# A change to a kernel

A Trainium2 kernel in raw Bass. Each change is traced through the code before it is run; then its result is given, and at the end why.

## The inputs

From the reference program:

~~~python
D_MODEL = 1024
BATCH = 1
SEQ = 512
DEPTH = 2
GRID_W = 64
CTX_LEN = 256
EPS = 1e-6
F_GROUPS = 4
F_GROUP_DIM = D_MODEL // 16
F_WIDTH = F_GROUPS * F_GROUP_DIM
M_HEADS = 4
M_HEAD_DIM = 3 * D_MODEL // 32
M_WIDTH = M_HEADS * M_HEAD_DIM
M_CHUNK = 64
K_CONV = 5
A_HEADS = 4
A_NOPE = 64
A_ROPE = 32
A_V = 3 * D_MODEL // 32
A_WIDTH = A_HEADS * A_V
Q_LORA = D_MODEL // 4
KV_LORA = D_MODEL // 8
Q_BLOCK = 128
ROPE_THETA = 10000.0
MLP_HIDDEN = 4 * D_MODEL
IN_WIDTHS = (F_WIDTH, M_WIDTH, M_WIDTH, M_WIDTH, M_WIDTH, 4 * M_HEADS, Q_LORA, KV_LORA, A_ROPE)
IN_WIDTH = F_WIDTH + 4 * M_WIDTH + 4 * M_HEADS + Q_LORA + KV_LORA + A_ROPE
MIX_WIDTH = F_WIDTH + M_WIDTH + A_WIDTH
HEAD_DIM = 64
A_Q_HEADS = 8
A_KV_HEADS = 2
B_GROUPS = ((128, 1), (512, 4), (2048, 16))
B_HEADS = 4
N_B = len(B_GROUPS)
D_FF = 4 * D_MODEL
A_Q_W = A_Q_HEADS * HEAD_DIM
A_KV_W = A_KV_HEADS * HEAD_DIM
B_W = B_HEADS * HEAD_DIM
IN_W = sum(IN_SIZES)
_drawn_inputs = setup_inputs
def setup_inputs(seed=0):
    out = dict(first_inputs(seed))
    for name, value in second_inputs(seed + 1).items():
        if name != "x":
            out[name + "_2"] = value
    return out
def setup_inputs(seed=0):
    import zlib
    import numpy as np
    out = dict(_drawn_inputs(seed))
    spreads = {}
    factors = {'g_norm1': 8.0,
     'g_norm2': 4.667,
     'g_mlstm': 8.0,
     'g_q_norm': 8.0,
     'g_kv_norm': 8.0,
     'g_final': 3.007,
     'g_mix_2': 4.308,
     'q_norm_a_2': 8.0,
     'k_norm_a_2': 8.0,
     'q_norm_b_2': 8.0,
     'k_norm_b_2': 8.0}
    for name, (base, spread) in spreads.items():
        noise = np.random.default_rng([zlib.crc32(name.encode()), seed]).standard_normal(out[name].shape)
        drawn = base * np.exp(spread * noise) if base else spread * noise
        out[name] = __import__('jax').numpy.asarray(drawn.astype(out[name].dtype))
    for name, factor in factors.items():
        out[name] = (out[name] * factor).astype(out[name].dtype)
    return out
~~~

## The kernel

This version passes the check below. Parts that the changes do not touch are left out, as marked.

~~~python
from contextlib import ExitStack, contextmanager
import concourse.bass as bass
from concourse import mybir
P = 128
D = 1024
KC = D // P
S = 512
C = 256
T_ALL = S + C
NT = S // P
NTC = T_ALL // P
EPS = 1e-6
MH, MD = 4, 96
NOPE, ROPE, AV = 64, 32, 96
FG = 64
HID = 4096
GRP = 512
# ... lines 18 to 20 left out
HEADW = 2 * QS * 2 + KS + VS
PCOLS = 128
# ... lines 23 to 31 stand in the diff
ACT = mybir.ActivationFunctionType
AX = mybir.AxisListType
class Tally:
    def __init__(self, engine, name, per_pass):
        self.e, self.name, self.per_pass = engine, name, per_pass
        self.count, self.frames, self.tile, self.path = {}, [], 0, ()
    def _value(self, key):
        value = self.count.get(key, 0)
        for i, per in self.frames:
# ... lines 41 to 43 left out
    def next(self, key, k=1):
        self.count[key] = self.count.get(key, 0) + k
        return self._value(key)
# ... lines 47 to 49 left out
    def loop(self, n, name):
        where = (self.name, *self.path, name)
        per = self.per_pass.get(where, {})
        start = dict(self.count)
        tile = self.tile
        with self.e.Fori(0, n) as i:
            self.frames.append((i, per))
            self.path = (*self.path, name)
            yield i
            self.path = self.path[:-1]
# ... lines 60 to 65 stand in the diff
def segments(n):
    return [(0, S)] if n == S else [(0, S), (S, n)]
def program(nc, io, per_pass):
    with ExitStack() as ctx:
        def sb(name, shape, dt=F32):
            return ctx.enter_context(nc.sbuf_tensor(name, shape, dt))
        def sem(name):
            return ctx.enter_context(nc.semaphore(name))
        x = sb("x", [P, KC, T_ALL])
        h_hi = sb("h_hi", [P, KC, T_ALL], F32R)
        h_lo = sb("h_lo", [P, KC, T_ALL], F32R)
# ... lines 77 to 79 left out
        w_lo = [sb(f"w_lo{i}", [P, TILE], F32R) for i in range(2)]
        raw = [sb(f"raw{i}", [P, TILE]) for i in range(2)]
        arena = sb("arena", [P, ARENA])
# ... lines 83 to 91 stand in the diff
        eps = sb("eps", [P, 1])
        small = sb("small", [P, 80])
        pp = [ctx.enter_context(nc.psum_tensor(f"pair{i}", [P, PAIR_COLS], F32)) for i in range(4)]
        H32, U32 = h_hi[:].bitcast(F32), u_hi[:].bitcast(F32)
# ... lines 96 to 98 left out
        def area(off, *shape, parts=P):
            n = 1
            for s in shape:
                n *= s
            assert off + n <= ARENA, (off, shape)
            v = arena[0:parts, off:off + n]
            if len(shape) == 2:
                v = v.rearrange("p (a b) -> p a b", b=shape[1])
            if len(shape) == 3:
                v = v.rearrange("p (a b c) -> p a b c", b=shape[1], c=shape[2])
            return v
# ... lines 110 to 112 left out
        tile_used = sem("tile_used")
        job_act = sem("job_for_act")
        job_dve = sem("job_for_dve")
        pair_free = [sem(f"pair_free{i}") for i in range(4)]
        phase = sem("phase_done")
        phase_seen = sem("phase_seen")
        own_act = sem("own_act")
# ... lines 120 to 126 stand in the diff
        act_pe = sem("act_pe")
        dve_act = sem("dve_act")
        dve_pe = sem("dve_pe")
# ... lines 130 to 137 left out
        sq_free = sem("square_free")
# ... lines 139 to 145 left out
        y_done = sem("y_scaled")
        yt_free = sem("y_transposed_free")
# ... lines 148 to 154 stand in the diff
        n_t = [area((4 + i) * T_ALL, T_ALL) for i in range(2)]
        n_f = [area((6 + i) * T_ALL, T_ALL) for i in range(2)]
        m_r = [area((8 + i) * T_ALL, T_ALL) for i in range(2)]
# ... lines 158 to 166 stand in the diff
        emc = area(984, NTC, 36)
        va = area(1200, NTC, MH, MD + 1)
# ... lines 169 to 299 left out
        S_PAIR = (1, 0, 1, 0, 1, 0)
        @block.sync
# ... lines 302 to 307 stand in the diff
                    sp.wait_ge(w_lo_done, t.next(w_lo_done))
                    sp.dma_start(raw[slot][:], io["wt"][i * 2 + slot]).then_inc(raw_in[slot], 16)
            for slot in range(2):
                sp.wait_ge(raw_in[slot], 16 * (n_tiles // 2))
            sp.wait_ge(phase, N_PHASES * 4)
            sp.dma_start(io["out"], x[:, :, 0:S]).then_inc(out_done, 16)
            sp.wait_ge(out_done, 16)
        @block.tensor
# ... lines 316 to 322 stand in the diff
                pe.wait_ge(phase, t.next(phase, 4))
                pe.sem_inc(phase_seen, 1)
            def take_pair(p):
                pe.wait_ge(pair_free[p], t.next(pair_free[p]))
            def pair_read(p):
                pe.wait_ge(pair_free[p], t.now(pair_free[p], 1))
# ... lines 329 to 335 left out
            def feature_job(w, kc, rows, c0, m, width, rhs, n, p, signal, k_wait=None):
                take_pair(p)
                for k in range(kc):
                    if k_wait:
                        k_wait(k)
                    for i, (a, b) in enumerate(passes(w, rhs)):
                        for lo, hi in segments(n):
                            mm = pe.matmul(pp[p][0:m, lo:hi], a[0:rows, k * width + c0:k * width + c0 + m],
                                           b[0:rows, k, lo:hi], start=(k == 0 and i == 0),
                                           stop=(k == kc - 1 and i == 2))
                mm.then_inc(signal, 1)
            def plain_job(p, parts, signal):
                take_pair(p)
                for out, a, b, first, last in parts:
                    mm = pe.matmul(out, a, b, start=first, stop=last)
                mm.then_inc(signal, 1)
            U, H = (u_hi, u_lo), (h_hi, h_lo)
            def token_job(w, c0, m, width, toks, p, signal):
                take_pair(p)
                for at, tok in toks:
                    for k in range(KC):
                        for i, (a, b) in enumerate(passes(H, w)):
# ... lines 358 to 380 stand in the diff
                    w = tile()
                    if j == 0:
                        pair_read(0)
                        pair_read(1)
                    for c in range(per_tile):
# ... lines 386 to 410 stand in the diff
                nt = n // P
# ... lines 412 to 521 left out
            def mla(n):
# ... lines 523 to 537 left out
                for h in range(MH):
# ... lines 539 to 546 left out
                    for i in range(NTC):
                        at = i * AV if i < 3 else S + (i - 3) * AV
                        mm = pe.matmul(pp[1][:, at:at + AV], a_ckv[:, i * P:(i + 1) * P],
                                       a_hw[:, 4 * QS + KS:HEADW], start=True, stop=True)
                    mm.then_inc(job_act, 1)
                    pair_read(0)
                    pair_read(1)
                    pe.wait_ge(dve_pe, t.next(dve_pe))
# ... lines 555 to 579 stand in the diff
                for j in range(4):
                    rope_chunks(1, 1, P, True)
# ... lines 582 to 600 left out
            def gates():
# ... lines 602 to 607 left out
                for _ in range(4):
                    w = tile()
                    for c in range(2):
                        take_pair(c)
                        for out, ks in ((0, range(4)), (S, range(4, 6))):
                            for k in ks:
                                for i, (a, b) in enumerate(passes(w, (u6_hi, u6_lo))):
                                    mm = pe.matmul(pp[c][:, out:out + S], a[:, k * 256 + c * P:k * 256 + (c + 1) * P],
                                                   b[:, k, :], start=(k == ks[0] and i == 0),
                                                   stop=(k == ks[-1] and i == 2))
                        mm.then_inc(tile_used if c else job_dve, 1)
                barrier()
                for _ in range(4):
                    w = tile()
# ... lines 622 to 645 stand in the diff
            t = Tally(act, "act", per_pass)
            for p in range(4):
                act.sem_inc(pair_free[p], 1)
            def barrier():
                act.drain().then_inc(phase, 1)
                act.wait_ge(phase, t.next(phase, 4))
                act.sem_inc(phase_seen, 1)
            def finish(ins, *signals):
                ins.then_inc(own_act, 1)
                act.wait_ge(own_act, t.next(own_act))
                for s in signals:
                    act.sem_inc(s, 1)
            def split():
                slot = t.tile % 2
                t.tile += 1
                act.wait_ge(raw_in[slot], t.next(raw_in[slot], 16))
                act.wait_ge(tile_used, t.next("split"))
                act.activation(w_hi[slot][:], raw[slot][:], ACT.Copy).then_inc(w_hi_done, 1)
            def job(last=False):
                if last:
                    act.wait_ge(tile_used, t.now("split", 1))
                else:
                    act.wait_ge(job_act, t.next(job_act))
            def rsqrt_mean(out, psum, width, p, to=act_dve):
# ... lines 670 to 704 stand in the diff
                            job(last=c == 1)
# ... lines 706 to 716 stand in the diff
                    act.activation(f_pf[:, c, 0:n], pp[c][:, 0:n], ACT.Copy).then_inc(pair_free[c], 1)
                for c in range(2):
                    job()
                    act.activation(u_hi[:, c, 0:n], pp[c][:, 0:n], ACT.Copy).then_inc(act_dve, 1)
# ... lines 721 to 797 left out
            def mla(n, layer):
# ... lines 799 to 815 left out
                for h in range(MH):
                    job()
                    act.activation(a_kt[0:64, :], pp[0][0:64, 0:T_ALL], ACT.Copy).then_inc(pair_free[0], 1)
                    job()
                    act.activation(a_vh[:, 0:3, :].rearrange("p a b -> p (a b)"), pp[1][:, 0:288], ACT.Copy)
                    act.activation(a_vh[:, 3:6, :].rearrange("p a b -> p (a b)"), pp[1][:, S:S + 288], ACT.Copy)\
                       .then_inc(pair_free[1], 1)
# ... lines 823 to 830 stand in the diff
                        split()
                    job(last=closes and i % per_tile == per_tile - 1)
                    act.wait_ge(rope_done, t.next(rope_done) + (1 if count == 1 else 0))
                    act.activation(r_qg[i % 2], pp[i % 2][:, 0:S], ACT.Copy,
                                   scale=prm[:, col + i:col + i + 1]).then_inc(act_pool, 1)
                    act.activation(r_sq[i % 2], pp[i % 2][:, 0:S], ACT.Square).then_inc(pair_free[i % 2], 1)
                product(0)
                for i in range(count):
                    if i + 1 < count:
                        product(i + 1)
# ... lines 841 to 847 stand in the diff
                    job(last=i == 1)
                    act.activation(g_va[:, 2 * i:2 * i + 2, :].rearrange("p a b -> p (a b)"), pp[i][:, 0:256], ACT.Copy)\
                       .then_inc(pair_free[i], 1)
# ... lines 851 to 866 left out
            def gates():
# ... lines 868 to 875 left out
                for i in range(4):
                    split()
                    for c in range(2):
# ... lines 879 to 910 stand in the diff
            t = Tally(dve, "dve", per_pass)
            dve.sem_inc(w_lo_done, 2)
            dve.sem_inc(sq_free, 2)
            dve.sem_inc(decay_free, 2)
            dve.sem_inc(num_free, 1)
            dve.sem_inc(yt_free, 1)
            dve.sem_inc(rope_done, 2)
            def barrier():
                dve.drain().then_inc(phase, 1)
                dve.wait_ge(phase, t.next(phase, 4))
                dve.sem_inc(phase_seen, 1)
            def finish(ins, *signals):
                ins.then_inc(own_dve, 1)
                dve.wait_ge(own_dve, t.next(own_dve))
                for s in signals:
                    dve.sem_inc(s, 1)
            def split():
                slot = t.tile % 2
                t.tile += 1
                t.next("split")
                dve.wait_ge(w_hi_done, t.next(w_hi_done))
                dve.tensor_tensor(w_lo[slot][:], raw[slot][:], w_hi[slot][:].bitcast(F32), ALU.subtract)\
                   .then_inc(w_lo_done, 1)
            def job(last=False):
                if last:
                    dve.wait_ge(tile_used, t.now("split", 1))
                else:
# ... lines 938 to 998 stand in the diff
                            dve.wait_ge(hid_hi, t.next(hid_hi))
                            dve.wait_ge(hid_full, t.next(hid_full) + 2)
                            dve.tensor_tensor(u_lo[:, 2 * half + c, 0:n], m_f[c][:, 0:n], U32[:, 2 * half + c, 0:n],
                                              ALU.subtract).then_inc(hid_lo, 1)
                    for half in range(2):
# ... lines 1004 to 1012 stand in the diff
                    dve.tensor_copy(f_v[:, i, :], pp[i % 2][:, 0:512]).then_inc(pair_free[i % 2], 1)
                for c in range(2):
                    heard()
                    dve.tensor_tensor(u_lo[:, c, 0:n], pp[c][:, 0:n], U32[:, c, 0:n], ALU.subtract)\
                       .then_inc(pair_free[c], 1)
                out_proj(n, 1, 8)
            def mlstm(n):
# ... lines 1020 to 1026 left out
                F, B_ = slice(0, 32), slice(32, 36)
# ... lines 1028 to 1138 left out
                        dve.tensor_scalar(nbc[:, c:c + 1], mxc[:, c:c + 1], -u["scale"], None, ALU.mult)\
# ... lines 1140 to 1151 left out
            def mla(n):
# ... lines 1153 to 1172 left out
                for h in range(MH):
# ... lines 1174 to 1176 left out
                    dve.tensor_tensor(a_t1, pp[0][0:96, 0:S], a_cos, ALU.mult).then_inc(pair_free[0], 1)
                    job()
# ... lines 1179 to 1185 stand in the diff
                    if (i + 1) % per_tile == 0 and i + 1 < count:
                        split()
                    job()
                    finish(dve.tensor_tensor(r_tm[i % 2], pp[3][:, 0:S], b_sin, ALU.mult), pair_free[3])
                    dve.wait_ge(pool_dve, t.next(pool_dve))
                    finish(dve.tensor_tensor(r_tm[i % 2], r_tm[i % 2], r_qc, ALU.add))
# ... lines 1192 to 1198 stand in the diff
                    attend(pair_units("gqa"), gqa_dest(j))
# ... lines 1200 to 1207 left out
            def gates():
# ... lines 1209 to 1217 left out
                for i in range(4):
                    split()
                    for c in range(2):
# ... lines 1221 to 1227 left out
                        dve.tensor_tensor(h_lo[:, j, 0:S], a, H32[:, j, 0:S], ALU.subtract)
                barrier()
                for i in range(4):
# ... lines 1231 to 1259 stand in the diff
            t = Tally(pool, "pool", per_pass)
            pool.sem_inc(hid_full, 2)
            pool.sem_inc(hid_lo, 2)
            def barrier():
# ... lines 1264 to 1277 stand in the diff
            def mlstm(n):
# ... lines 1279 to 1282 left out
                for a in range(2):
                    pool.memset(pad[a][:, 0:2], 0.0)
                    pool.memset(pad[a][:, 258:260], 0.0)
                    ins = pool.memset(pad[a][:, 772:774], 0.0)
                ins.then_inc(pool_dve, 1)
                for h in range(MH):
# ... lines 1289 to 1293 left out
                    for j in range(NTC):
# ... lines 1295 to 1297 left out
                        for d in range(2):
                            diag = spans(j, d, ctx_q)[1]
                            sign = 1 if d == 0 else -1
                            ins = pool.affine_select(out=dec[d][j % 2][:, diag:diag + P], in_=negm_b[d][:, diag:diag + P],
# ... lines 1302 to 1304 left out
            def rope_chunks(count, slots):
                for i in range(count):
                    pool.wait_ge(act_pool, t.next(act_pool))
                    pool.wait_ge(rope_done, t.next(rope_done) + 1)
                    pool.tensor_tensor(r_qc, r_qg[i % slots], b_cos, ALU.mult).then_inc(pool_dve, 1)
            pool.memset(ones[:], 1.0)
            pool.memset(eps[:], EPS)
# ... lines 1312 to 1329 stand in the diff
                pool.wait_ge(const_in["dilated"], t.next("dilated", 32))
                rope_chunks(12, 2)
# ... lines 1332 to 1339 stand in the diff
    k = w.shape[0] // rows
    t = np.zeros((P, TILE), w.dtype)
    t[:rows, :k * w.shape[1]] = w.reshape(k, rows, -1).transpose(1, 0, 2).reshape(rows, -1)
# ... lines 1343 to 1353 left out
    tiles = []
# ... lines 1355 to 1418 left out
    f4 = np.float32
# ... lines 1420 to 1435 left out
    fconst = np.concatenate(parts + [fb], 1).astype(f4)
# ... lines 1437 to 1448 left out
        (np.concatenate([np.cos(v) for v in (a16[0], a16[0], a16[1], a16[1])]),
         np.concatenate([-np.sin(a16[0]), np.sin(a16[0]), -np.sin(a16[1]), np.sin(a16[1])]),
         np.arange(64).reshape(2, 2, 16)[:, ::-1].reshape(-1)),
# ... lines 1452 to 1456 left out
        for half in range(2):
# ... lines 1458 to 1466 left out
    return dict(fconst=fconst, mrope=mrope, brope=brope, mask=mask.reshape(P, -1), ident=np.eye(P, dtype=f4))
B_COLS = 2 * P + 2 * S
def _pack(a):
    import numpy as np
    f4 = np.float32
    out = _constants()
    out["wt"] = _weights(a)
    def cols(v):
        return v.reshape(-1, P).T
    x = np.concatenate([a["x"][0], a["ctx"][0]], 0)
    out["xt"] = np.ascontiguousarray(x.T.reshape(KC, P, T_ALL).transpose(1, 0, 2).reshape(P, -1))
# ... lines 1478 to 1484 stand in the diff
        i = l % 2
        b, w = (a["b_mod"], a["w_mod"]) if first else (a["b_ada_2"], a["w_ada_2"])
        g1, g2 = (a["g_norm1"], a["g_norm2"]) if first else (a["g_mix_2"], a["g_mlp_2"])
        c0, c1 = (a["c"][0], a["c_ctx"]) if first else (a["c_2"][0], a["c_2"][0])
        prm[l, :, PB:PB + 48] = cols(b[i])
# ... lines 1490 to 1496 stand in the diff
            bg = a["b_gates"][i].reshape(2, 2, MH)
            for d in range(2):
                prm[l, 32 * d:32 * d + MH, PBI] = bg[d, 0]
# ... lines 1500 to 1508 left out
        else:
            prm[l, :, PQA] = np.tile(a["q_norm_a_2"][i], 2)
            prm[l, :, PKA] = np.tile(a["k_norm_a_2"][i], 2)
# ... lines 1512 to 1518 stand in the diff
    io = {k: nc.dram_tensor(f"in_{k}_dram", v.shape, F32, kind="ExternalInput").ap() for k, v in arrays.items()}
    io["out"] = nc.dram_tensor("out_dram", _OUT, F32, kind="ExternalOutput").ap()
# ... lines 1521 to 1533 left out
~~~

## The check

Each version is built for the chip and then run in the instruction-level simulator with its race detector on. The run must end, and the outputs must be finite and agree with the reference within bounds. A version can fail by a data race, a semaphore race, a deadlock, NaN or inf, wrong values, a read of memory that it has not written, or a refusal by the build. The simulator fills memory that was never written with NaN and refuses most reads of bytes that still belong to an earlier tile. The race detector takes semaphore waits and drains, with what follows from them, as order. Queue order serves between TensorE's matmuls and transposes, except in the row-tile case below; on another engine it does not order a compute instruction's write after an earlier compute instruction's read, whatever the distance. It also counts as data races, when nothing orders them, two engines on one PSUM bank and 32-partition quadrant, reads included; two matmuls from different row tiles of one tiling mode into one bank and quadrant; and two Pool instructions in which different Q7 cores both read or both write the same 16 partitions, the cores being counted from each operand's start partition. A wait on an engine's compute instruction covers its earlier compute instructions. Most reads of SBUF or PSUM bytes last written under another tensor's name are refused, padding included.

## Change 1, to the kernel above

~~~diff
--- before.py
+++ after.py
@@ -23,9 +23,10 @@
 NEG = -1e30
 PB, PG1, PG2, PGQ, PGKV, PBI, PBF, PCONV, PGM = 0, 48, 56, 64, 66, 67, 68, 69, 109
 PQA, PKA, PQB = 64, 65, 66
-MODT = 12
+MODT = 24
+MOD_FIRST, MOD_RING = 6, 3
 ARENA = 15360
-N_PHASES = 1 + 2 * 8 + 1 + 2 * 9 + 1
+N_PHASES = 2 + 2 * 5 + 1 + 2 * 5
 F32 = mybir.dt.float32
 F32R = mybir.dt.float32r
 ALU = mybir.AluOpType
@@ -60,6 +61,7 @@
             self.frames.pop()
         assert (self.tile - tile) % 2 == 0, where
         step = {k: v - start.get(k, 0) for k, v in self.count.items() if v != start.get(k, 0)}
+        assert per in ({}, step), where
         self.per_pass[where] = step
         for k, v in step.items():
             self.count[k] += (n - 1) * v
@@ -83,9 +85,7 @@
         ident = sb("ident", [P, P])
         ones = sb("ones", [P, P])
         prm = sb("prm", [P, PCOLS])
-        cvec = sb("cvec", [P, KC, 2])
-        cexp = sb("cexp", [P, KC, 2])
-        cact = sb("cact", [P, KC, 2])
+        cact = sb("cact", [P, 4, KC, 2])
         mod = sb("mod", [P, 48, 2])
         gain = sb("gain", [P, 2, KC, 2])
         gfin = sb("gfin", [P, KC])
@@ -120,7 +120,7 @@
         own_dve = sem("own_dve")
         own_pool = sem("own_pool")
         const_in = {n: sem(f"const_in_{n}") for n in ("start", "fourier", "mla", "gqa", "dilated", "prm")}
-        mod_in = [sem(f"mod_in{i}") for i in range(3)]
+        mod_in = [sem(f"mod_in{i}") for i in range(MOD_FIRST)]
         mod_used = sem("mod_used")
         act_dve = sem("act_dve")
         act_pool = sem("act_pool")
@@ -148,7 +148,13 @@
         head_w = sem("head_weights_in")
         out_done = sem("out_done")
         x_in = sem("x_in")
-        mod_tile = [area(i * KC * 512, KC, 512) for i in range(3)]
+        x_done = sem("x_chunk_final")
+        h_ready = sem("h_chunk_ready")
+        t_even = sem("x_scaled_even")
+        mod_first = [area(i * KC * 256, KC, 256) for i in range(MOD_FIRST)]
+        mod_ring = [area(12 * T_ALL + i * KC * 256, KC, 256) for i in range(MOD_RING)]
+        cvec = area(MOD_FIRST * KC * 256, 4, KC, 2)
+        cexp = area(MOD_FIRST * KC * 256 + 4 * KC * 2, 4, KC, 2)
         n_sq = [area(i * T_ALL, T_ALL) for i in range(2)]
         n_acc = area(2 * T_ALL, T_ALL)
         n_r = area(3 * T_ALL, T_ALL)
@@ -158,9 +164,9 @@
         m_f = [area((10 + i) * T_ALL, T_ALL) for i in range(2)]
         f_pf = area(0, 2, T_ALL)
         f_v = area(1536, NTC, 512)
-        f_c = area(4608, 2, NT, S)
-        f_cc = area(8704, 2, 2, C)
-        f_b = area(9728, 256)
+        f_c = area(8 * T_ALL, 2, NT, S)
+        f_cc = area(8 * T_ALL + 2 * NT * S, 2, 2, C)
+        f_b = area(8 * T_ALL + 2 * NT * S + 4 * C, 256)
         F_CONST = 2 * NT * S + 2 * 2 * C + 256
         g_negm = area(0, T_ALL, parts=36)
         ac = area(768, NTC, 36)
@@ -302,6 +308,13 @@
         def _(sp):
             t = Tally(sp, "sp", per_pass)
             sp.dma_start(x[:].rearrange("p a b -> p (a b)"), io["xt"]).then_inc(x_in, 16)
+            with t.loop(MODT // MOD_FIRST, "mod") as i:
+                for s in range(MOD_FIRST):
+                    used = t.next(mod_used)
+                    if s % 2 == 0:
+                        sp.wait_ge(mod_used, used)
+                        sp.dma_start(mod_first[s].rearrange("p a b -> p (a b)"), io["modw"][i * MOD_FIRST + s])\
+                          .then_inc(mod_in[s], 16)
             n_tiles = io["wt"].shape[0]
             with t.loop(n_tiles // 2, "tiles") as i:
                 for slot in range(2):
@@ -316,7 +329,7 @@
         def _(pe):
             t = Tally(pe, "pe", per_pass)
             pe.sem_inc(tile_used, 2)
-            pe.sem_inc(mod_used, 3)
+            pe.sem_inc(mod_used, MOD_FIRST)
             pe.sem_inc(pv_done, 2)
             def barrier():
                 pe.drain().then_inc(phase, 1)
@@ -358,23 +371,26 @@
                             mm = pe.matmul(pp[p][:, at:at + m], a[:, k, tok], b[:, k * width + c0:k * width + c0 + m],
                                            start=(k == 0 and i == 0), stop=(k == KC - 1 and i == 2))
                 mm.then_inc(signal, 1)
-            def mod_phase():
-                barrier()
+            def mod_products(layer, slots, i):
+                for s, w in enumerate(slots):
+                    pe.wait_ge(mod_in[s], t.next(mod_in[s], 16))
+                    for c in range(2):
+                        for k in range(KC):
+                            mm = pe.matmul(pp[3][:, bass.ds(i * (4 * len(slots)) + (S + s * 4 + c * 2), 2)],
+                                           w[:, k, c * P:(c + 1) * P], cact[:, layer, k, :],
+                                           start=(k == 0), stop=(k == KC - 1))
+                    mm.then_inc(mod_used, 1)
+            def first_mod():
                 pe.wait_ge(dve_pe, t.next(dve_pe))
                 pe.sem_inc(phase_seen, 1)
-                with t.loop(MODT // 3, "mod") as i:
-                    for s in range(3):
-                        pe.wait_ge(mod_in[s], t.next(mod_in[s], 16))
-                        for c in range(4):
-                            for k in range(KC):
-                                mm = pe.matmul(pp[3][:, bass.ds(i * 24 + (S + s * 8 + c * 2), 2)],
-                                               mod_tile[s][:, k, c * P:(c + 1) * P], cact[:, k, :],
-                                               start=(k == 0), stop=(k == KC - 1))
-                        mm.then_inc(mod_used, 1)
+                with t.loop(MODT // MOD_FIRST, "mod") as i:
+                    mod_products(0, mod_first, i)
             def norm(n):
                 barrier()
                 pe.wait_ge(dve_pe, t.next(dve_pe))
                 plain_job(0, [(pp[0][:, a:b], ones[:], n_acc[:, a:b], True, True) for a, b in segments(n)], job_act)
+            def h_wait(k):
+                pe.wait_ge(h_ready, t.next(h_ready))
             def out_proj(kc, rows, n, tiles, per_tile, c_wide):
                 j = 0
                 for _ in range(tiles):
@@ -386,25 +402,29 @@
                         feature_job(w, kc, rows, c * P, P, c_wide, U, n, j % 2,
                                     tile_used if c == per_tile - 1 else job_dve)
                         j += 1
-            def mlp_group(n):
-                for _ in range(2):
+            def mlp_group(n, layer, i, first_group):
+                for half in range(2):
                     w = tile()
                     for c in range(2):
-                        feature_job(w, KC, P, c * P, P, 256, H, n, c, tile_used if c else job_act)
+                        feature_job(w, KC, P, c * P, P, 256, H, n, c, tile_used if c else job_act,
+                                    h_wait if first_group and half == c == 0 else None)
                 for half in range(2):
                     w = tile()
                     for c in range(4):
                         first = (lambda k: pe.wait_ge(hid_lo, t.next(hid_lo) + 2)) if half == 0 and c == 0 else None
                         feature_job(w, 4, P, c * P, P, 512, U, n, c % 2, tile_used if c == 3 else job_dve, first)
-            def mlp(n):
-                barrier()
-                with t.loop(HID // GRP, "mlp"):
-                    mlp_group(n)
+                if layer < 3:
+                    mod_products(layer + 1, mod_ring, i)
+            def mlp(n, layer):
+                mlp_group(n, layer, 0, True)
+                with t.loop(HID // GRP - 2, f"mlp{layer}") as i:
+                    mlp_group(n, layer, i + 1, False)
+                mlp_group(n, layer, HID // GRP - 1, False)
             def fourier(n):
-                barrier()
                 w = tile()
                 for c in range(2):
-                    feature_job(w, KC, P, c * P, P, 256, H, n, c, tile_used if c else job_act)
+                    feature_job(w, KC, P, c * P, P, 256, H, n, c, tile_used if c else job_act,
+                                None if c else h_wait)
                 pair_read(0)
                 pair_read(1)
                 pe.wait_ge(const_in["fourier"], t.next("fourier", 16))
@@ -555,25 +575,26 @@
                     attend(head_units(n // P, a_qt, a_kt, a_vh, 96 ** -0.5, AV, True, a_p, a_pt, a_y))
                 pe.wait_ge(yt_free, t.now(yt_free, 1))
                 out_proj(MH, 96, n, 2, 4, 512)
-            def rope_chunks(count, per_tile, width, closes):
+            def rope_chunks(count, per_tile, width, closes, k_wait=None):
                 w = [None]
                 def product(i):
                     if i % per_tile == 0:
                         w[0] = tile()
                     last = closes and i % per_tile == per_tile - 1
-                    feature_job(w[0], KC, P, (i % per_tile) * P, P, width, H, S, i % 2, tile_used if last else job_act)
+                    feature_job(w[0], KC, P, (i % per_tile) * P, P, width, H, S, i % 2, tile_used if last else job_act,
+                                k_wait if i == 0 else None)
                 product(0)
                 for i in range(count):
                     if i + 1 < count:
                         product(i + 1)
                     pair_read(i % 2)
+                    if k_wait:
+                        pe.wait_ge(const_in["gqa"], t.next("gqa", 16))
                     plain_job(2, [(pp[2][:, 0:S], b_blk, r_sq[i % 2], True, True)], job_act)
                     plain_job(3, [(pp[3][:, 0:S], b_perm, r_qg[i % 2], True, True)], job_dve)
                 return w[0]
             def gqa():
-                barrier()
-                pe.wait_ge(const_in["gqa"], t.next("gqa", 16))
-                w = rope_chunks(1, 1, 256, False)
+                w = rope_chunks(1, 1, 256, False, h_wait)
                 for i in range(2):
                     toks = [(a * P, slice((2 * i + a) * P, (2 * i + a + 1) * P)) for a in range(2)]
                     token_job(w, P, P, 256, toks, i, tile_used if i else job_act)
@@ -622,24 +643,23 @@
                     for c in range(2):
                         feature_job(w, KC, P, c * P, P, 256, H, S, c, tile_used if c else job_dve)
             barrier()
+            first_mod()
             for layer in range(2):
                 n = T_ALL if layer == 0 else S
-                mod_phase()
                 norm(T_ALL)
                 fourier(n)
                 mlstm(n)
                 mla(n)
                 norm(n)
-                mlp(n)
+                mlp(n, layer)
             norm(S)
-            with t.loop(2, "layer"):
-                mod_phase()
+            for layer in range(2, 4):
                 norm(S)
                 gqa()
                 dilated()
                 gates()
                 norm(S)
-                mlp(S)
+                mlp(S, layer)
             barrier()
         @block.scalar
         def _(act):
@@ -670,35 +690,51 @@
                 finish(act.activation(out, psum, ACT.Ln, bias=eps[0:out.shape[0], 0:1], scale=1.0 / width),
                        *([pair_free[p]] if p is not None else []))
                 act.activation(out, out, ACT.Exp, scale=-0.5).then_inc(to, 1)
-            def mod_phase(layer):
-                barrier()
-                act.dma_start(prm[:], io["prm"][layer]).then_inc(const_in["prm"], 16)
-                act.dma_start(cvec[:].rearrange("p a b -> p (a b)"), io["cv"][layer]).then_inc(const_in["prm"], 16)
-                act.wait_ge(const_in["prm"], t.next("prm", 32))
-                act.activation(cexp[:], cvec[:], ACT.Exp, scale=-1.0).then_inc(act_dve, 1)
-                with t.loop(MODT // 3, "mod") as i:
-                    for s in range(3):
-                        act.wait_ge(mod_used, t.next(mod_used))
-                        act.dma_start(mod_tile[s].rearrange("p a b -> p (a b)"),
-                                      io["modw"][layer * MODT + (i * 3 + s)]).then_inc(mod_in[s], 16)
-            def norm(n, which=None):
-                barrier()
+            def load_mod(layer, slots, i, s):
+                act.dma_start(slots[s].rearrange("p a b -> p (a b)"),
+                              io["modw"][i * len(slots) + (layer * MODT + s)]).then_inc(mod_in[s], 16)
+            def first_mod():
+                act.dma_start(prm[:], io["prm"][0]).then_inc(const_in["prm"], 16)
+                act.wait_ge(const_in["start"], 48)
+                act.activation(cexp, cvec, ACT.Exp, scale=-1.0).then_inc(act_dve, 1)
+                with t.loop(MODT // MOD_FIRST, "mod") as i:
+                    for s in range(MOD_FIRST):
+                        used = t.next(mod_used)
+                        if s % 2:
+                            act.wait_ge(mod_used, used)
+                            load_mod(0, mod_first, i, s)
+            def square(j, n):
+                act.wait_ge(x_done, t.next(x_done))
+                act.wait_ge(sq_free, t.next(sq_free))
+                act.activation(n_sq[j % 2][:, 0:n], x[:, j, 0:n], ACT.Square).then_inc(act_dve, 1)
+            def norm(n, which=None, fresh=False, early=None):
+                if fresh:
+                    for j in range(KC):
+                        square(j, n)
+                barrier()
+                if early:
+                    early()
+                job()
+                if which is None:
+                    rsqrt_mean(n_r[:, 0:n], pp[0][:, 0:n], D, 0)
+                    return
+                finish(act.activation(n_r[:, 0:n], pp[0][:, 0:n], ACT.Ln, bias=eps[:, 0:1], scale=1.0 / D), pair_free[0])
+                finish(act.activation(n_r[:, 0:n], n_r[:, 0:n], ACT.Exp, scale=-0.5), act_dve, act_pool)
                 for j in range(KC):
-                    act.wait_ge(sq_free, t.next(sq_free))
-                    act.activation(n_sq[j % 2][:, 0:n], x[:, j, 0:n], ACT.Square).then_inc(act_dve, 1)
-                job()
-                rsqrt_mean(n_r[:, 0:n], pp[0][:, 0:n], D, 0)
-                if which is None:
-                    return
-                for j in range(KC):
-                    act.wait_ge(dve_act, t.next(dve_act))
+                    if j % 2:
+                        act.wait_ge(dve_act, t.next(dve_act))
+                    else:
+                        act.wait_ge(t_even, t.next(t_even))
                     for s, (a, b) in enumerate(segments(n)):
                         ins = act.activation(h_hi[:, j, a:b], n_t[j % 2][:, a:b], ACT.Identity,
                                              bias=mod[:, 24 * which + j, s:s + 1], scale=gain[:, which, j, s:s + 1])
                     ins.then_inc(act_dve, 1)
-            def mlp(n):
-                barrier()
-                with t.loop(HID // GRP, "mlp"):
+            def mlp(n, layer):
+                def group(i, last):
+                    if layer < 3:
+                        for s in range(MOD_RING):
+                            act.wait_ge(mod_used, t.next(mod_used) + MOD_FIRST - MOD_RING)
+                            load_mod(layer + 1, mod_ring, i, s)
                     for half in range(2):
                         split()
                         for c in range(2):
@@ -706,11 +742,20 @@
                             act.wait_ge(hid_full, t.next(hid_full))
                             finish(act.activation(m_r[c][:, 0:n], pp[c][:, 0:n], ACT.Relu), pair_free[c])
                             act.activation(u_hi[:, 2 * half + c, 0:n], m_r[c][:, 0:n], ACT.Square).then_inc(hid_hi, 1)
-                    split()
-                    split()
+                    for half in range(2):
+                        split()
+                        if last and layer < 3:
+                            for c in range(4):
+                                square(4 * half + c, n)
+                if layer < 3:
+                    act.dma_start(prm[:], io["prm"][layer + 1]).then_inc(const_in["prm"], 16)
+                group(0, False)
+                with t.loop(HID // GRP - 2, f"mlp{layer}") as i:
+                    group(i + 1, False)
+                group(HID // GRP - 1, True)
+            def fourier_constants():
+                act.dma_start(arena[:, 8 * T_ALL:8 * T_ALL + F_CONST], io["fconst"]).then_inc(const_in["fourier"], 16)
             def fourier(n):
-                barrier()
-                act.dma_start(arena[:, 4608:4608 + F_CONST], io["fconst"]).then_inc(const_in["fourier"], 16)
                 split()
                 for c in range(2):
                     job(last=c == 1)
@@ -823,8 +868,10 @@
                     if h + 1 < MH:
                         act.dma_start(a_hw, io["headw"][layer * MH + h + 1]).then_inc(head_w, 16)
                     attend(head_units(n // P, a_qt, a_kt, a_vh, 96 ** -0.5, AV, True, a_p, a_pt, a_y), mla_dest(h, n))
-                split()
-                split()
+                for i in range(2):
+                    split()
+                    for c in range(4):
+                        square(4 * i + c, n)
             def rope_chunks(count, per_tile, col, closes):
                 def product(i):
                     if i % per_tile == 0:
@@ -841,7 +888,6 @@
                     job()
                     rsqrt_mean(r_r[i % 2], pp[2][:, 0:S], 64, 2)
             def gqa():
-                barrier()
                 act.dma_start(arena[:, 0:B0], io["brope"][0]).then_inc(const_in["gqa"], 16)
                 rope_chunks(1, 1, PKA, False)
                 for i in range(2):
@@ -879,32 +925,33 @@
                         act.wait_ge(dve_act, t.next(dve_act))
                         act.activation(h_hi[:, 2 * i + c, 0:S], mx_f[2 * c], ACT.Copy).then_inc(act_dve, 1)
                 barrier()
-                for _ in range(4):
+                for i in range(4):
                     split()
+                    square(2 * i, S)
+                    square(2 * i + 1, S)
             act.dma_start(ident[:], io["ident"]).then_inc(const_in["start"], 16)
             act.dma_start(gfin[:], io["gfin"]).then_inc(const_in["start"], 16)
-            act.wait_ge(const_in["start"], 32)
+            act.dma_start(cvec.rearrange("p a b c -> p (a b c)"), io["cv"]).then_inc(const_in["start"], 16)
             act.wait_ge(x_in, 16)
+            barrier()
+            first_mod()
             split()
-            barrier()
             for layer in range(2):
                 n = T_ALL if layer == 0 else S
-                mod_phase(layer)
-                norm(T_ALL, 0)
+                norm(T_ALL, 0, fresh=layer == 0, early=fourier_constants)
                 fourier(n)
                 mlstm(n)
                 mla(n, layer)
                 norm(n, 1)
-                mlp(n)
+                mlp(n, layer)
             norm(S)
-            with t.loop(2, "layer") as layer:
-                mod_phase(layer + 2)
-                norm(S, 0)
+            for layer in range(2, 4):
+                norm(S, 0, fresh=layer == 2)
                 gqa()
                 dilated()
                 gates()
                 norm(S, 1)
-                mlp(S)
+                mlp(S, layer)
             barrier()
         @block.vector
         def _(dve):
@@ -938,61 +985,78 @@
                     dve.wait_ge(job_dve, t.next(job_dve))
             def heard(k=1):
                 dve.wait_ge(act_dve, t.next(act_dve, k))
-            def residual(j, n, p, which):
+            def residual(j, n, p, which, squares=False):
                 for s, (a, b) in enumerate(segments(n)):
                     ins = dve.scalar_tensor_tensor(x[:, j, a:b], pp[p][:, a:b], mod[:, 16 + 24 * which + j, s:s + 1],
                                                    x[:, j, a:b], ALU.mult, ALU.add)
-                ins.then_inc(pair_free[p], 1)
-            def out_proj(n, tiles, per_tile):
+                if not squares:
+                    ins.then_inc(pair_free[p], 1)
+                    return
+                finish(ins, pair_free[p], x_done)
+                if j:
+                    add_square(j - 1, n)
+                if j == KC - 1:
+                    add_square(j, n)
+            def add_square(j, n):
+                heard()
+                if j == 0:
+                    ins = dve.tensor_copy(n_acc[:, 0:n], n_sq[0][:, 0:n])
+                else:
+                    ins = dve.tensor_tensor(n_acc[:, 0:n], n_acc[:, 0:n], n_sq[j % 2][:, 0:n], ALU.add)
+                finish(ins, sq_free, *([dve_pe] if j == KC - 1 else []))
+            def out_proj(n, tiles, per_tile, squares=False):
                 j = 0
                 for _ in range(tiles):
                     split()
                     for c in range(per_tile):
                         job(last=c == per_tile - 1)
-                        residual(j, n, j % 2, 0)
+                        residual(j, n, j % 2, 0, squares)
                         j += 1
-            def mod_phase():
-                barrier()
+            def first_mod():
                 heard()
-                finish(dve.tensor_scalar(cexp[:], cexp[:], 1.0, None, ALU.add))
-                finish(dve.reciprocal(cexp[:], cexp[:]))
-                dve.tensor_tensor(cact[:], cvec[:], cexp[:], ALU.mult).then_inc(dve_pe, 1)
-                dve.wait_ge(mod_used, t.next(mod_used, MODT) + 3)
+                finish(dve.tensor_scalar(cexp, cexp, 1.0, None, ALU.add))
+                finish(dve.reciprocal(cexp, cexp))
+                dve.tensor_tensor(cact[:], cvec, cexp, ALU.mult).then_inc(dve_pe, 1)
+                set_mod()
+            def set_mod():
+                dve.wait_ge(const_in["prm"], t.next("prm", 16))
+                dve.wait_ge(mod_used, t.next(mod_used, MODT) + MOD_FIRST)
                 finish(dve.tensor_tensor(mod[:], pp[3][:, S:S + 96].rearrange("p (a b) -> p a b", b=2),
                                          prm[:, PB:PB + 48].unsqueeze(2).to_broadcast([P, 48, 2]), ALU.add))
                 for which, col in ((0, PG1), (1, PG2)):
                     dve.scalar_tensor_tensor(gain[:, which], mod[:, 24 * which + 8:24 * which + 16, :], 1.0,
                                              prm[:, col:col + 8].unsqueeze(2).to_broadcast([P, 8, 2]), ALU.add, ALU.mult)
-            def norm(n, which=None):
-                barrier()
-                for j in range(KC):
-                    heard()
-                    if j == 0:
-                        ins = dve.tensor_copy(n_acc[:, 0:n], n_sq[0][:, 0:n])
-                    else:
-                        ins = dve.tensor_tensor(n_acc[:, 0:n], n_acc[:, 0:n], n_sq[j % 2][:, 0:n], ALU.add)
-                    finish(ins, sq_free, *([dve_pe] if j == KC - 1 else []))
+            def norm(n, which=None, fresh=False):
+                if fresh:
+                    for j in range(KC):
+                        if which == 0 and t.count.get("first", 0) == 0:
+                            dve.sem_inc(x_done, 1)
+                        add_square(j, n)
+                    t.count["first"] = 1
+                barrier()
                 heard()
                 if which is None:
                     for j in range(KC):
-                        dve.scalar_tensor_tensor(x[:, j, 0:n], x[:, j, 0:n], gfin[:, j:j + 1], n_r[:, 0:n],
-                                                 ALU.mult, ALU.mult)
+                        finish(dve.scalar_tensor_tensor(x[:, j, 0:n], x[:, j, 0:n], gfin[:, j:j + 1], n_r[:, 0:n],
+                                                        ALU.mult, ALU.mult), x_done)
                     return
                 def scaled(j):
                     finish(dve.tensor_tensor(n_t[j % 2][:, 0:n], x[:, j, 0:n], n_r[:, 0:n], ALU.mult), dve_act)
-                scaled(0)
+                scaled(1)
                 for j in range(KC):
-                    if j + 1 < KC:
-                        scaled(j + 1)
+                    if j % 2 == 0:
+                        dve.wait_ge(t_even, t.next(t_even))
+                        if j:
+                            scaled(j + 1)
                     for s, (a, b) in enumerate(segments(n)):
                         ins = dve.tensor_scalar(n_f[j % 2][:, a:b], n_t[j % 2][:, a:b], gain[:, which, j, s:s + 1],
                                                 mod[:, 24 * which + j, s:s + 1], ALU.mult, ALU.add)
                     finish(ins)
                     heard()
-                    dve.tensor_tensor(h_lo[:, j, 0:n], n_f[j % 2][:, 0:n], H32[:, j, 0:n], ALU.subtract)
-            def mlp(n):
-                barrier()
-                with t.loop(HID // GRP, "mlp"):
+                    dve.tensor_tensor(h_lo[:, j, 0:n], n_f[j % 2][:, 0:n], H32[:, j, 0:n], ALU.subtract)\
+                       .then_inc(h_ready, 1)
+            def mlp(n, layer):
+                def group(last):
                     for half in range(2):
                         split()
                         for c in range(2):
@@ -1004,9 +1068,14 @@
                         split()
                         for c in range(4):
                             job(last=c == 3)
-                            residual(4 * half + c, n, c % 2, 1)
+                            residual(4 * half + c, n, c % 2, 1, last and layer < 3)
+                group(False)
+                with t.loop(HID // GRP - 2, f"mlp{layer}"):
+                    group(False)
+                group(True)
+                if layer < 3:
+                    set_mod()
             def fourier(n):
-                barrier()
                 split()
                 for i in range(n // P):
                     job()
@@ -1179,7 +1248,7 @@
                     finish(dve.tensor_tensor(a_t2, pp[1][0:96, 0:S], a_sin, ALU.mult), pair_free[1])
                     dve.tensor_tensor(a_qt[:, 0:S], a_t1, a_t2, ALU.add).then_inc(dve_pe, 1)
                     attend(head_units(n // P, a_qt, a_kt, a_vh, 96 ** -0.5, AV, True, a_p, a_pt, a_y), mla_dest(h, n))
-                out_proj(n, 2, 4)
+                out_proj(n, 2, 4, squares=True)
             def rope_chunks(count, per_tile, dests):
                 split()
                 for i in range(count):
@@ -1192,7 +1261,6 @@
                     heard()
                     dve.tensor_tensor(dests[i], r_tm[i % 2], r_r[i % 2], ALU.mult).then_inc(rope_done, 1)
             def gqa():
-                barrier()
                 rope_chunks(1, 1, [g_kt])
                 for j in range(4):
                     rope_chunks(1, 1, [g_qt])
@@ -1231,29 +1299,28 @@
                     split()
                     for c in range(2):
                         job(last=c == 1)
-                        residual(2 * i + c, S, c, 0)
-            dve.wait_ge(const_in["start"], 32)
+                        residual(2 * i + c, S, c, 0, squares=True)
+            dve.wait_ge(const_in["start"], 48)
             dve.wait_ge(x_in, 16)
+            barrier()
+            first_mod()
             split()
-            barrier()
             for layer in range(2):
                 n = T_ALL if layer == 0 else S
-                mod_phase()
-                norm(T_ALL, 0)
+                norm(T_ALL, 0, fresh=layer == 0)
                 fourier(n)
                 mlstm(n)
                 mla(n)
                 norm(n, 1)
-                mlp(n)
+                mlp(n, layer)
             norm(S)
-            with t.loop(2, "layer"):
-                mod_phase()
-                norm(S, 0)
+            for layer in range(2, 4):
+                norm(S, 0, fresh=layer == 2)
                 gqa()
                 dilated()
                 gates()
                 norm(S, 1)
-                mlp(S)
+                mlp(S, layer)
             barrier()
         @block.gpsimd
         def _(pool):
@@ -1264,14 +1331,25 @@
                 pool.drain().then_inc(phase, 1)
                 pool.wait_ge(phase, t.next(phase, 4))
                 pool.sem_inc(phase_seen, 1)
-            def mlp(n):
-                barrier()
-                with t.loop(HID // GRP, "mlp"):
+            def norm(n):
+                barrier()
+                pool.wait_ge(act_pool, t.next(act_pool))
+                for j in range(0, KC, 2):
+                    if j:
+                        pool.wait_ge(h_ready, t.next(h_ready, 2) - 1)
+                    pool.tensor_tensor(n_t[0][:, 0:n], x[:, j, 0:n], n_r[:, 0:n], ALU.mult).then_inc(t_even, 1)
+                t.next(h_ready, 2)
+            def mlp(n, layer):
+                def group():
                     for i in range(4):
                         pool.wait_ge(hid_hi, t.next(hid_hi))
                         pool.wait_ge(hid_lo, t.next(hid_lo))
                         pool.tensor_tensor(m_f[i % 2][:, 0:n], m_r[i % 2][:, 0:n], m_r[i % 2][:, 0:n], ALU.mult)\
                             .then_inc(hid_full, 1)
+                group()
+                with t.loop(HID // GRP - 2, f"mlp{layer}"):
+                    group()
+                group()
             def plus_one(v):
                 pool.wait_ge(act_pool, t.next(act_pool))
                 pool.tensor_scalar(v, v, 1.0, None, ALU.add).then_inc(pool_dve, 1)
@@ -1312,18 +1390,14 @@
             barrier()
             for layer in range(2):
                 n = T_ALL if layer == 0 else S
-                barrier()
-                barrier()
-                barrier()
+                norm(T_ALL)
                 mlstm(n)
                 barrier()
-                barrier()
-                mlp(n)
+                norm(n)
+                mlp(n, layer)
             barrier()
-            with t.loop(2, "layer"):
-                barrier()
-                barrier()
-                barrier()
+            for layer in range(2, 4):
+                norm(S)
                 pool.wait_ge(const_in["gqa"], t.next("gqa", 16))
                 rope_chunks(5, 1)
                 barrier()
@@ -1332,8 +1406,8 @@
                 barrier()
                 barrier()
                 barrier()
-                barrier()
-                mlp(S)
+                norm(S)
+                mlp(S, layer)
             barrier()
 def _w_tile(w, cols=None, rows=P):
     import numpy as np
@@ -1478,7 +1552,7 @@
     out["gfin"] = np.ascontiguousarray(cols(a["g_final"]))
     prm = np.zeros((4, P, PCOLS), f4)
     cv = np.zeros((4, P, KC, 2), f4)
-    modw = np.zeros((4 * MODT, P, KC * 512), f4)
+    modw = np.zeros((4 * MODT, P, KC * 256), f4)
     headw = np.zeros((2 * MH, P, HEADW), f4)
     for l in range(4):
         first = l < 2
@@ -1490,7 +1564,7 @@
         prm[l, :, PG1:PG1 + 8] = cols(g1[i])
         prm[l, :, PG2 if first else PG2:(PG2) + 8] = cols(g2[i])
         cv[l, :, :, 0], cv[l, :, :, 1] = cols(c0), cols(c1)
-        modw[l * MODT:(l + 1) * MODT] = w[i].reshape(KC, P, MODT, 512).transpose(2, 1, 0, 3).reshape(MODT, P, -1)
+        modw[l * MODT:(l + 1) * MODT] = w[i].reshape(KC, P, MODT, 256).transpose(2, 1, 0, 3).reshape(MODT, P, -1)
         if first:
             prm[l, :, PGQ:PGQ + 2] = cols(a["g_q_norm"][i])
             prm[l, :, PGKV] = a["g_kv_norm"][i]
@@ -1512,7 +1586,7 @@
             for g in range(3):
                 prm[l, :, PQB + 2 * g] = np.tile(a["q_norm_b_2"][i, g], 2)
                 prm[l, :, PQB + 2 * g + 1] = np.tile(a["k_norm_b_2"][i, g], 2)
-    out.update(prm=prm, cv=cv.reshape(4, P, -1), modw=modw, headw=headw)
+    out.update(prm=prm, cv=np.ascontiguousarray(cv.transpose(1, 0, 2, 3).reshape(P, -1)), modw=modw, headw=headw)
     return out
 _OUT = (P, KC, S)
 def build(nc, arrays, per_pass):
~~~

### Trace

1. The diff, hunk by hunk.
 - Constants: MODT 12→24, MOD_FIRST 6, MOD_RING 3, `N_PHASES = 2 + 2 * 5 + 1 + 2 * 5`.
 - Tally: an assert on `per`.
 - Buffers: `cact` holds 4 layers; `cvec` and `cexp` move to the arena.
 - Semaphores: `mod_in` becomes 6; `x_done`, `h_ready` and `t_even` are new.
 - Arena: `mod_first`, `mod_ring`, and the Fourier constants from 6144.
 - SP: loads the even first-layer modulation tiles.
 - PE: `mod_products` writes `pp[3]`; barriers leave mod, fourier, gqa and mlp; the mlp loop is peeled.
 - ACT: `square`, odd first-layer mod loads, ring loads, a prm load, `early`.
 - DVE: `add_square`, `set_mod`, and odd-chunk scaling in `norm`.
 - Pool: a `norm` that scales even chunks.
 - The layer loop over 2..3 is unrolled.
 - Host: modw and cv are repacked.

2. Modulation tiles. `mod_first` occupies 6·2048 = 12288 columns; `cvec` and `cexp` follow, 64 each, up to 12416. `mod_ring` starts at 12·768 = 9216 and ends at 9216+3·2048 = 15360 = ARENA. Does the ring meet `m_f`? `m_f` covers 7680..9215, so there is no overlap. The first loop makes 4 passes of 6 tiles. `i*24 + S + s*4 + c*2` ends at 72+20+2 = 94, plus S, so 96 columns are filled. The ring makes 8 passes of 3 tiles at stride 12 and again ends at 94. Both layouts match `[P,48,2]`.

3. Counts on `mod_used`. It is seeded with 6. The first loop waits for 1..6, then 7..12, so slot s is refilled only after its previous use. In the ring, after 24 uses, the first wait is 25+3 = 28 against 30 present. The next group's first wait is 28+3 = 31, which is the first use of the earlier group. `set_mod` waits 24+6 = 30, then 54. These agree. SP and ACT split slots by parity in the first loop, and later ACT increments on slots 0 and 2 follow completed loads.

4. `norm` exchange. DVE does `scaled(1)`, then waits `t_even` for j=0. Pool writes `n_t[0]` for j=0 and for j=2 waits until `h_ready` has risen by 1, which is chunk 0. That DVE instruction follows `heard()`, so ACT's read of `n_t[0]` is over. At j=2 DVE runs `scaled(3)`, after chunk 1 was heard. At j=6 Pool waits for 5 chunks and DVE runs `scaled(7)`. ACT waits for 4 values of `dve_act` and 4 of `t_even`. No cycle appears. Pool touches only SBUF operands, which is legal.

5. Early squares. In the last mlp group `finish(ins, pair_free[p], x_done)` releases chunk j; ACT squares it and DVE adds square j-1 after residual j. For j=0 nothing is added; at j=7 both 6 and 7 are. `sq_free` starts at 2, so squares 0 and 1 proceed and square 2 waits for add 0, which follows residual 1. ACT performs both splits it owes before each set of four squares. With layer 3 no squares are made on either side. The final `norm(S)` of the first model gives 8 `x_done`, consumed by the fresh squares of layer 2; layer 0 supplies 8 itself by `dve.sem_inc(x_done, 1)`. The counts close.

6. Removed barriers. The Fourier work needs h: `h_wait` waits on each `h_ready`, and the constants are loaded in `early`, after the norm barrier. They start at 6144, past `n_t` at 3072..4607 and `n_f` ending at 6143. The mlp uses `h_wait` for its first product of the first group only, and later products follow on the same engine. Those accesses keep an order in the printed lines.

7. Number of phases, from Pool, where the barriers are plainest. Old: initial 1. Per layer of the first model: three barriers, mlstm's, one, one, and mlp's, which is 6 + mlstm. Middle: 1. Per layer of the second: three, one after `rope_chunks(5, 1)`, three, one, and mlp's = 9. Final: 1. The old constant 1+2·8+1+2·9+1 = 37 fits with mlstm = 2; those lines are partly left out, but 8 per layer fixes the number.

8. New count. First model per layer: norm 1, mlstm 2, one, norm 1 = 5. Second model per layer: norm 1, one after `rope_chunks(5, 1)`, three, norm 1 = 6. Removed there are the mod, gqa and mlp barriers, and 9-3 = 6. Does any other engine lose one more? PE, ACT and DVE each lose exactly those three, so 6 agrees on all. The total is 1 + 10 + 1 + 12 + 1 = 25, while the constant gives 2+10+1+10 = 23.

9. Where this bites. SP waits `sp.wait_ge(phase, N_PHASES * 4)`, now 92, where the final barrier makes 100. Barrier numbers: 12 is the middle norm, 13..18 layer 2, 19..24 layer 3, 25 final. Barrier 24 is layer 3's second norm, so 92 is met inside `gates` of layer 3, before that layer's mlp.

10. Does another wait hold SP back? SP also waits `raw_in[slot]` for all tiles. The last tile arrives once `w_lo_done` of the tile two earlier is in; that is DVE's split in the final mlp group, before the last residuals. The last group has four tiles: two up, two down. The final load needs only the split of its second up tile. DVE's eight residuals over `x[:, j, 0:S]` come after that split, in the two down tiles.

11. So `sp.dma_start(io["out"], x[:, :, 0:S])` may be issued while DVE's `scalar_tensor_tensor` still writes x. `raw_in` says that data arrived in `raw`, and neither it nor phase 92 covers those writes. Nothing makes DVE wait on the output DMA either. The read and the writes share bytes and have no order on any schedule. Stale x in the output would be a later effect.

12. Weighing: the modulation ring, the square pipeline and the Pool split close in the printed lines. The phase constant is two short, and the unordered output read against the last residual writes is certain. The forecast is a data race on `x`, met before any comparison of values; a hang is not expected, since 92 is below the 100 reached.

Verdict before the run: it fails with a data race (chance of passing: 4 in 100).

### Result

The version failed with a data race.

~~~text
RaceCondition: Single-core race (core 0)
READ(x) without proper synchronization with prior op WRITE(x) which is DVE instruction #2488, but this READ is only synchronized with DVE instructions through #2487. The current op is SDMA packets on HWDGE queue of SP (qSPDynamicHW) engines 0,1,2,3,4,5,6,7,8,9,10,11,12,13,14,15 (#243 on engine 0).
Prior Instruction I-22752 : DVE TensorScalarPtr wait:S[job_for_dve]>=497 out=[dt.float32@x_set:[[6144, 128], [1, 512]]] in=[dt.float32@pair0_set:[[1024, 128], [1, 512]], dt.float32@mod_set+80:[[96, 128], [1, 1]], dt.float32@x_set:[[6144, 128], [1, 512]]] op0=AluOpType.mult reverse0=False op1=AluOpType.add reverse1=False apply_transpose=False is_tensor_scalar_addr=False is_scalar_tensor_tensor=True is_tensor_tensor_scan=False negate_second_output=False  update:S[pair_free0]++1
Current Instruction I-118 :  SP DMACopy wait:S[phase_done]>=92 out=[dt.float32@out_dram_set:[[512, 1024], [1, 1], [1, 512]]] in=[dt.float32@x_set:[[6144, 128], [768, 8], [1, 512]]] queue=qSPDynamicHW mode=Copy oob_is_err=True cce_op=AluOpType.bypass single_packet=False ant_dge_precooked=False  update:S[out_done]+=16
~~~

## Trying a fix

Steps 8 to 11 found this fault. SP's output DMA (I-118) waits for `phase_done` at 92, which is `N_PHASES` 23 times four, while `job_for_dve` 497 gates the layer 3 residual write of `x` that it leaves uncovered (#2488, against #2487). The constant needs `2 * 6` in its last term, making 25 and 100.

~~~diff
--- before.py
+++ after.py
@@ -27,5 +27,5 @@
 MOD_FIRST, MOD_RING = 6, 3
 ARENA = 15360
-N_PHASES = 2 + 2 * 5 + 1 + 2 * 5
+N_PHASES = 2 + 2 * 5 + 1 + 2 * 6
 F32 = mybir.dt.float32
 F32R = mybir.dt.float32r
~~~

At 100 the wait covers the final barrier, whose DVE drain follows every residual write of `x`, so the output DMA is ordered behind them. If the left-out barriers of `mlstm` were fewer than two a layer, 100 would never come and SP would hang; the old constant of 37 speaks against that. The run had already reached layer 3 without another race, so wrong values are the main remaining risk, and the repacked modulation tiles trace correctly. Chance of passing: 89 in 100.

The patched version passed the check.

The patched version passed, though it was not run on a chip. The run confirms that 100 is reached, and no race remains, so the wait for 100 follows the last writes of `x`. Fewer barriers in `mlstm`, whose lines are left out, would have hung SP, and more would have let the wait pass before the last MLP; so it has its two barriers a layer. The run also bears out the repacked tiles by value. The patch cures the fault: SP waits for the last barrier, which it needs. It gives up no part of the change, only the overlap that was the race. No other printed line depends on `N_PHASES`.

## Why change 1 failed

The output DMA must wait for an event that follows every write of `x`. DVE's part of the last barrier, `dve.drain().then_inc(phase, 1)`, is such an event. Before the change the constant 37 made SP wait for 148, the last barrier's count, and that protected these lines.

The code settles that a chip is exposed too: nothing orders the output DMA after the residuals, and the Trainium skill's DMA page says that any semaphore wait happens on the issuing sequencer, not in the DMA engines. The output could miss last contributions; this was not run on a chip.

The trace in hindsight. The forecast of the trace was right. Steps 8 and 9 decided it.

Step 10 is false in a detail: "The final load needs only the split of its second up tile". The upfront `split()` makes splits run ahead of the tiles, and the message orders the read up to the instruction before a residual with j = 0; the instruction printed just before such a residual is the `split()` of the first down half. Step 10 also rested on the tile count, whose lines are left out. So the waits on `raw_in` cover DVE up to that later `split()`, not only up to the split of the second up tile. The conclusion of step 10 stands, since all eight residuals of the last group follow this `split()` too.

Step 5 is also false in a detail: "ACT performs both splits it owes before each set of four squares". It performs one `split()` before each set, and DVE likewise one before each four residuals, so the counts still close.

Step 7 inferred two barriers in `mlstm` from the old total; the patched version confirms 5 barriers per layer in the first model and 6 in the second. Its pass also settles the doubts of steps 2 to 6, as far as the simulator goes.

To carry over. When a change removes or moves barriers, recount the calls on each engine that takes part and compare the total with every constant that stands for a number of barriers. Then check whether any other wait before the output DMA covers the last writes to its source.
